# Finer pacing of the DRAM weight sums and row copies, and a split, reordered tail for the last row tile's final norm

A Trainium2 kernel in Tile, reviewed for correctness before it was run.

## The reference

~~~python
import math
import jax, jax.numpy as jnp
from jax import lax
import numpy as np
D_MODEL = 1024
BATCH = 1
SEQ = 512
DEPTH = 2
DEC_BATCH = 1
DEC_SEQ = 512
PAST_LEN = 128
N_MIXERS = 2
EXPAND = 2
D_INNER = EXPAND * D_MODEL
N_HEADS = 8
DA_HEAD_DIM = D_INNER // (2 * N_HEADS)
DA_V_DIM = 2 * DA_HEAD_DIM
DA_QK_WIDTH = 2 * N_HEADS * DA_HEAD_DIM
DA_IN = 2 * DA_QK_WIDTH + 2 * D_INNER
ROPE_THETA = 10000.0
Q_BLOCK = 128
RET_QK_DIM = D_MODEL // N_HEADS
RET_V_DIM = D_INNER // N_HEADS
RET_QK_WIDTH = N_HEADS * RET_QK_DIM
RET_IN = 2 * RET_QK_WIDTH + 2 * D_INNER
RET_CHUNK = 128
RET_ROT_BASE = 10000.0
N_ATTN_LAYERS = (DEPTH + 1) // 2
N_RET_LAYERS = DEPTH // 2
NORM_EPS = 1e-6
SUBLN_EPS = 1e-5
kernel_name = "diffattn_retnet_bidir_encoder"
def rms_norm(x, g, eps):
    xf = x.astype(jnp.float32)
    y = xf * lax.rsqrt(jnp.mean(xf * xf, axis=-1, keepdims=True) + eps)
    return (y * g.astype(jnp.float32)).astype(x.dtype)
def rotary_half(x):
    S, d = x.shape[1], x.shape[-1]
    inv = ROPE_THETA ** (-jnp.arange(0, d, 2, dtype=jnp.float32) / d)
    ang = jnp.arange(S, dtype=jnp.float32)[:, None] * inv[None, :]
    cos = jnp.cos(ang)[None, :, None, :].astype(x.dtype)
    sin = jnp.sin(ang)[None, :, None, :].astype(x.dtype)
    x1, x2 = x[..., : d // 2], x[..., d // 2:]
    return jnp.concatenate([x1 * cos - x2 * sin, x2 * cos + x1 * sin], axis=-1)
def retention_rotate(x):
    S, d = x.shape[1], x.shape[-1]
    angle = 1.0 / (RET_ROT_BASE ** jnp.linspace(0.0, 1.0, d // 2, dtype=jnp.float32))
    ang = jnp.arange(S, dtype=jnp.float32)[:, None] * angle[None, :]
    cos = jnp.cos(ang)[None, :, None, :].astype(x.dtype)
    sin = jnp.sin(ang)[None, :, None, :].astype(x.dtype)
    xp = x.reshape(*x.shape[:-1], d // 2, 2)
    x0, x1 = xp[..., 0], xp[..., 1]
    return jnp.stack([x0 * cos - x1 * sin, x1 * cos + x0 * sin], axis=-1).reshape(x.shape)
def diff_attention(h, w_in, lq1, lk1, lq2, lk2, subln_g, w_out, lambda_init):
    B, S, _ = h.shape
    proj = h @ w_in
    q, k, v, gate = jnp.split(proj, [DA_QK_WIDTH, 2 * DA_QK_WIDTH, 2 * DA_QK_WIDTH + D_INNER], axis=-1)
    q = rotary_half(q.reshape(B, S, 2 * N_HEADS, DA_HEAD_DIM)) * (DA_HEAD_DIM ** -0.5)
    k = rotary_half(k.reshape(B, S, 2 * N_HEADS, DA_HEAD_DIM))
    v = v.reshape(B, S, N_HEADS, DA_V_DIM)
    f32 = jnp.float32
    lam = (jnp.exp(jnp.sum(lq1.astype(f32) * lk1.astype(f32)))
           - jnp.exp(jnp.sum(lq2.astype(f32) * lk2.astype(f32))) + lambda_init)
    n_blk = S // Q_BLOCK
    q_blocks = q.reshape(B, n_blk, Q_BLOCK, 2 * N_HEADS, DA_HEAD_DIM).transpose(1, 0, 2, 3, 4)
    def block(qi):
        s = jnp.einsum('bqhd,bkhd->bhqk', qi, k).astype(f32)
        p = jax.nn.softmax(s, axis=-1).reshape(B, N_HEADS, 2, Q_BLOCK, S)
        a = (p[:, :, 0] - lam * p[:, :, 1]).astype(v.dtype)
        return jnp.einsum('bhqk,bkhe->bqhe', a, v)
    o = lax.map(block, q_blocks)
    o = o.transpose(1, 0, 2, 3, 4).reshape(B, S, N_HEADS, DA_V_DIM)
    o = rms_norm(o, subln_g, SUBLN_EPS) * (1.0 - lambda_init)
    o = o.reshape(B, S, D_INNER) * jax.nn.silu(gate)
    return o @ w_out
def retention_direction(q, k, v, log_g, include_diag):
    B, S, H, dk = q.shape
    dv = v.shape[-1]
    C = RET_CHUNK
    n_chunk = S // C
    dt = q.dtype
    idx = jnp.arange(C, dtype=jnp.float32)
    diff = idx[:, None] - idx[None, :]
    mask = (diff >= 0) if include_diag else (diff > 0)
    intra = jnp.where(mask[None], jnp.exp(jnp.where(mask, diff, 0.0)[None] * log_g[:, None, None]), 0.0).astype(dt)
    q_decay = jnp.exp((idx + 1.0)[:, None] * log_g[None, :]).astype(dt)
    k_decay = jnp.exp((C - 1.0 - idx)[:, None] * log_g[None, :]).astype(dt)
    chunk_decay = jnp.exp(C * log_g).astype(dt)
    def to_chunks(t):
        return t.reshape(B, n_chunk, C, H, t.shape[-1]).transpose(1, 0, 2, 3, 4)
    def step(state, inp):
        qc, kc, vc = inp
        scores = jnp.einsum('bqhd,bkhd->bhqk', qc, kc) * intra[None]
        o = (jnp.einsum('bhqk,bkhe->bqhe', scores, vc)
             + jnp.einsum('bqhd,bhde->bqhe', qc * q_decay[None, :, :, None], state))
        state = (state * chunk_decay[None, :, None, None]
                 + jnp.einsum('bkhd,bkhe->bhde', kc * k_decay[None, :, :, None], vc))
        return state, o
    state0 = jnp.zeros((B, H, dk, dv), dt)
    _, o = lax.scan(step, state0, (to_chunks(q), to_chunks(k), to_chunks(v)))
    return o.transpose(1, 0, 2, 3, 4).reshape(B, S, H, dv)
def bidir_retention(h, w_in, decay_fwd, decay_bwd, subln_g, w_out):
    B, S, _ = h.shape
    proj = h @ w_in
    q, k, v, gate = jnp.split(proj, [RET_QK_WIDTH, 2 * RET_QK_WIDTH, 2 * RET_QK_WIDTH + D_INNER], axis=-1)
    q = retention_rotate(q.reshape(B, S, N_HEADS, RET_QK_DIM))
    k = retention_rotate(k.reshape(B, S, N_HEADS, RET_QK_DIM)) * (RET_QK_DIM ** -0.5)
    v = v.reshape(B, S, N_HEADS, RET_V_DIM)
    log_g_f = -jnp.exp(decay_fwd.astype(jnp.float32))
    log_g_b = -jnp.exp(decay_bwd.astype(jnp.float32))
    o_f = retention_direction(q, k, v, log_g_f, True)
    o_b = jnp.flip(retention_direction(jnp.flip(q, 1), jnp.flip(k, 1), jnp.flip(v, 1), log_g_b, False), 1)
    o = rms_norm(o_f + o_b, subln_g, SUBLN_EPS)
    o = o.reshape(B, S, D_INNER) * jax.nn.silu(gate)
    return o @ w_out
def trunk(x, norm_g, da_w_in, da_lambda_q1, da_lambda_k1, da_lambda_q2, da_lambda_k2,
          da_subln_g, da_w_out, ret_w_in, ret_decay_fwd, ret_decay_bwd, ret_subln_g,
          ret_w_out, final_norm_g):
    for i in range(DEPTH):
        h = rms_norm(x, norm_g[i], NORM_EPS)
        j = i // N_MIXERS
        if i % N_MIXERS == 0:
            lambda_init = 0.8 - 0.6 * math.exp(-0.3 * i)
            x = x + diff_attention(h, da_w_in[j], da_lambda_q1[j], da_lambda_k1[j], da_lambda_q2[j],
                                   da_lambda_k2[j], da_subln_g[j], da_w_out[j], lambda_init)
        else:
            x = x + bidir_retention(h, ret_w_in[j], ret_decay_fwd[j], ret_decay_bwd[j],
                                    ret_subln_g[j], ret_w_out[j])
    return rms_norm(x, final_norm_g, NORM_EPS)
def setup_inputs(seed: int = 0) -> dict:
    key = jax.random.key(seed)
    ks = jax.random.split(key, 16)
    f32 = jnp.float32
    base_decay = jnp.log(-jnp.log1p(-(2.0 ** (-5.0 - jnp.arange(N_HEADS, dtype=f32)))))
    return {
        "x_prompt": jax.random.normal(ks[0], (BATCH, SEQ, D_MODEL), f32),
        "x_sample": jax.random.normal(ks[1], (DEC_BATCH, DEC_SEQ, D_MODEL), f32),
        "norm_g": 1.0 + 0.02 * jax.random.normal(ks[2], (DEPTH, D_MODEL), f32),
        "da_w_in": jax.random.normal(ks[3], (N_ATTN_LAYERS, D_MODEL, DA_IN), f32) * D_MODEL ** -0.5,
        "da_lambda_q1": 0.1 * jax.random.normal(ks[4], (N_ATTN_LAYERS, DA_HEAD_DIM), f32),
        "da_lambda_k1": 0.1 * jax.random.normal(ks[5], (N_ATTN_LAYERS, DA_HEAD_DIM), f32),
        "da_lambda_q2": 0.1 * jax.random.normal(ks[6], (N_ATTN_LAYERS, DA_HEAD_DIM), f32),
        "da_lambda_k2": 0.1 * jax.random.normal(ks[7], (N_ATTN_LAYERS, DA_HEAD_DIM), f32),
        "da_subln_g": 1.0 + 0.02 * jax.random.normal(ks[8], (N_ATTN_LAYERS, DA_V_DIM), f32),
        "da_w_out": jax.random.normal(ks[9], (N_ATTN_LAYERS, D_INNER, D_MODEL), f32) * D_INNER ** -0.5,
        "ret_w_in": jax.random.normal(ks[10], (N_RET_LAYERS, D_MODEL, RET_IN), f32) * D_MODEL ** -0.5,
        "ret_decay_fwd": base_decay[None] + 0.1 * jax.random.normal(ks[11], (N_RET_LAYERS, N_HEADS), f32),
        "ret_decay_bwd": base_decay[None] + 0.1 * jax.random.normal(ks[12], (N_RET_LAYERS, N_HEADS), f32),
        "ret_subln_g": 1.0 + 0.02 * jax.random.normal(ks[13], (N_RET_LAYERS, RET_V_DIM), f32),
        "ret_w_out": jax.random.normal(ks[14], (N_RET_LAYERS, D_INNER, D_MODEL), f32) * D_INNER ** -0.5,
        "final_norm_g": 1.0 + 0.02 * jax.random.normal(ks[15], (D_MODEL,), f32),
    }
def reference(x_prompt, x_sample, norm_g, da_w_in, da_lambda_q1, da_lambda_k1, da_lambda_q2,
              da_lambda_k2, da_subln_g, da_w_out, ret_w_in, ret_decay_fwd, ret_decay_bwd,
              ret_subln_g, ret_w_out, final_norm_g):
    y_prompt = trunk(x_prompt, norm_g, da_w_in, da_lambda_q1, da_lambda_k1, da_lambda_q2, da_lambda_k2,
                     da_subln_g, da_w_out, ret_w_in, ret_decay_fwd, ret_decay_bwd, ret_subln_g,
                     ret_w_out, final_norm_g)
    y_sample = trunk(x_sample, norm_g, da_w_in, da_lambda_q1, da_lambda_k1, da_lambda_q2, da_lambda_k2,
                     da_subln_g, da_w_out, ret_w_in, ret_decay_fwd, ret_decay_bwd, ret_subln_g,
                     ret_w_out, final_norm_g)
    return (y_prompt, y_sample)
_drawn_inputs = setup_inputs
def setup_inputs(seed=0):
    import zlib
    import numpy as np
    out = dict(_drawn_inputs(seed))
    spreads = {}
    factors = {'da_lambda_q1': 6.61, 'da_subln_g': 5.263, 'ret_subln_g': 5.626, 'final_norm_g': 2.862}
    for name, (base, spread) in spreads.items():
        noise = np.random.default_rng([zlib.crc32(name.encode()), seed]).standard_normal(out[name].shape)
        drawn = base * np.exp(spread * noise) if base else spread * noise
        out[name] = __import__('jax').numpy.asarray(drawn.astype(out[name].dtype))
    for name, factor in factors.items():
        out[name] = (out[name] * factor).astype(out[name].dtype)
    return out
~~~

## The kernel before

This version passed the check below.

Parts that the change does not touch are left out, as marked.

~~~python
import itertools
import math
from contextlib import ExitStack
import concourse.bass as bass
import concourse.tile as tile
from concourse import mybir
from concourse._compat import with_exitstack
F32 = mybir.dt.float32
F32R = mybir.dt.float32r
AF = mybir.ActivationFunctionType
ALU = mybir.AluOpType
AX = mybir.AxisListType
P = 128
S = 512
D = 1024
KT = D // P
NT = S // P
NH = 8
NG = 2
DI = 2048
SC = P ** -0.5
EPS = 1e-6
SUB_EPS = 1e-5
LAMBDA_INIT = 0.8 - 0.6 * math.exp(-0.3 * 0)
MAN = [mybir.EngineType.PE, mybir.EngineType.DVE, mybir.EngineType.Activation, mybir.EngineType.Pool,
       mybir.EngineType.SP]
ENGINES = ("PE", "ACT", "DVE", "POOL", "SP")
PASSES = ((0, 0), (0, 1), (1, 0))
WS_BUFS = [7, 7]
LEFT, LEFT1 = 2, 3
B_OF = dict(P1="B11", P2="B21", P5="T1", P6="T2", P3="B22", P7="T3", P4="T4")
B_SLOT = [dict(B11=[0, 1, 2, 3], B21=[4, 5, 6, 7], T1=[8, 9, 10, 11], T2=[14, 15, 12, 13], B22=[16, 17, 18, 19],
# ... lines 33 to 35 left out
BANK_OF = dict(P1="x", P6="x", P7="x", P4="x", P5="z", P3="z", P2="y")
OPENS = ("P1", "P5", "P2")
SEQ = ("P1", "P2", "P5", "P6", "P3", "P7", "P4")
class Buf:
    def __init__(self, plan, tag, bufs, make, at=None):
        self.tag, self.make, self.tile = tag, make, None
        self.ring = plan.rings.setdefault(tag, [])
# ... lines 43 to 55 left out
class Plan:
    WINDOW = 24
    AFTER = dict(PE=0.2, DVE=0.12, ACT=0.13, POOL=0.13, SP=0.0)
    GAP = dict(PE=0.0, DVE=0.11, ACT=0.1, POOL=0.1, SP=0.0)
    BUS = 380.0
    AHEAD = 15.0
    def __init__(self):
        self.rings, self.state, self.ops, self.places, self.holds, self.nows = {}, {}, [], [], {}, set()
    def op(self, eng, cost, fn, r=(), w=(), lands=0.0, kb=0, load=False, hold=0.0, now=False):
        n = len(self.ops)
        costs = eng if isinstance(eng, dict) else {eng: cost}
# ... lines 67 to 233 left out
):
# ... lines 235 to 239 left out
    sm = ctx.enter_context(tc.tile_pool(name="sm", bufs=1))
    cp = ctx.enter_context(tc.tile_pool(name="cp", bufs=1))
    ar = ctx.enter_context(tc.tile_pool(name="ar", bufs=1))
    wk = ctx.enter_context(tc.tile_pool(name="wk", bufs=1))
    pj = ctx.enter_context(tc.tile_pool(name="pj", bufs=1, space=bass.MemoryType.PSUM))
    sc = ctx.enter_context(tc.tile_pool(name="sc", bufs=1, space=bass.MemoryType.PSUM))
    dr = ctx.enter_context(tc.tile_pool(name="dr", bufs=1, space=bass.MemoryType.DRAM))
    SIZE = dict(ws=1024, raw=1024, st=1024, c=512, e=512, m=512, os=1024, on=256, og=256)
    places = {}
    cnt = [0]
    def view(pool, tag, i, size, shape, dt=F32):
# ... lines 251 to 255 left out
        if (tag, i) not in places:
            places[tag, i] = pool.tile([P, size], F32, tag=f"{tag}{i}", name=f"{tag}_{i}", bufs=1)
# ... lines 258 to 267 left out
    small = wk.tile([P, 1024], F32, tag="small", name="small", bufs=1)
# ... lines 269 to 277 left out
    arena = ar.tile([P, 18 * 1024 + 80], F32R, tag="arena", name="arena")
# ... lines 279 to 293 left out
    def place(name, shape, dt=F32, size=1024, pool=None):
        cnt[0] += 1
        label, n = f"b_{cnt[0]}", math.prod(shape[1:])
        def make(i):
            t = (pool or wk).tile([P, size], dt, tag=name, name=label, bufs=1)
# ... lines 299 to 306 left out
    def late_x(kind, i):
# ... lines 308 to 311 left out
        return [((lambda i=i: t[:, i * S:(i + 1) * S]), (t, i)) for i in range(2)]
    def turns(kind, shape, dt=F32):
        i = cnt_of.get(kind, 0)
        cnt_of[kind] = i + 1
        return late(kind, i % len(LATE[kind]), shape, dt)
    cnt_of = {}
    LATE = dict(q0=["raw0"], k0=["raw1"], v0=["raw2", "raw3"], aT0=["st0", "st1", "st2", "os0"], sg0=["os1"], F0=[3],
                aT1=[0, 1, 2, "os2"], k1=[4], q1=[5], v1=[6, 7], AB=[8, 9, 10], sg1=[26], F1=[27], wa=[20], wb=[21], S4=[24],
                w=[11, 14, 15, 16, 17, 18, 19, "ws5", "ws6", 25, 12, 13, 22, 23],
                AS=["ws0", "ws1", "ws2", "ws3", "ws4"], O=["m1", "m2", "m3"], rt=["e0", "e1", "e2"], out=["e3", "e4", "e5", "e6", "e7"], R=["m0", "c3"],
# ... lines 322 to 343 left out
    def os_t(dt=F32R, name="os"):
        return work("os", [P, 2, S], 3, dt, name)
    def col(n=1, tag="col", bufs=4):
        return work(tag, [P, n], bufs)
    BUFS = dict(pj=3, sc=2, o=2, tp=1, xs=1, x0=1, x1=1, y=1, z=1)
    BANKS = dict(pj=0, sc=3, o=5, tp=7, xs=3, x0=0, x1=7, y=1, z=2)
    def bank(tag, name=None):
        first = BANKS[tag]
        def make(i):
            n = first + i
            return view(pj if n < 3 else sc, "bank", n, S, [P, S])
        return Buf(plan, tag, BUFS[tag], make, lambda i: where(f"bank{first + i}"))
    def dram(shape, name):
        return dr.tile(shape, F32, tag=name, name=name)
    def run(gen):
        for _ in gen:
            pass
    def step(gen, n=1):
        for _ in range(n):
            next(gen, None)
    def act(n, fn, r, w):
        plan.op("ACT", 0.1 + 0.00083 * n, fn, r, w)
    def dve(n, fn, r, w):
        plan.op("DVE", 0.07 + 0.00104 * n, fn, r, w)
    def pool(n, fn, r, w):
        plan.op("POOL", 0.15 + 0.0024 * n, fn, r, w)
    def evac(n, out, src, scale, r, w, each=0.00115):
        def fn(e):
            if e == "ACT":
                nc.scalar.activation(out(), src(), AF.Copy, scale=scale())
            else:
                nc.vector.tensor_scalar(out(), src(), scale(), None, op0=ALU.mult)
        plan.op(dict(DVE=0.07 + each * n, ACT=0.1 + 0.00092 * n), 0, fn, r, w)
    def pe(cost, fn, r, w):
        plan.op("PE", cost, fn, r, w)
    def dma(out, in_, r, w, kb, eng=None, now=False):
        q = eng or nc.sync
        plan.op("SP" if eng is None else "ACT", 0.5, lambda: q.dma_start(out(), in_()), r, w, lands=2.0 + kb / 200.0,
                kb=kb, load=any(isinstance(k[0] if isinstance(k, tuple) else k, Buf) for k in w), now=now)
    def hi_of(n, dst, src, r, w):
        act(n, lambda: nc.scalar.copy(dst(), src()), r, w)
    def lo_of(n, dst, src, hi, r, w):
        dve(n, lambda: nc.vector.tensor_tensor(dst(), src(), hi().bitcast(F32), op=ALU.subtract), r, w)
    ident = const([P, P], "ident")
    dma(lambda: ident.t, lambda: ident_in, [], [ident], 64, nc.scalar)
    guard = const([P, 1], "guard")
    dve(4, lambda: nc.vector.memset(guard.t, 256 * SUB_EPS), [], [guard])
    mhalf = const([P, NT], "mhalf")
    dve(4, lambda: nc.vector.memset(mhalf.t, -0.5), [], [mhalf])
    gcol = const([P, 28], "gcol")
    dma(lambda: gcol[:, 0:20], lambda: gains_in, [], [gcol], 10, nc.scalar)
    for i, (lo, hi, by) in enumerate(((8, 16, math.sqrt(D)), (16, 18, 8.0 * (1.0 - LAMBDA_INIT)), (18, 20, 8.0))):
        dve(8, lambda lo=lo, hi=hi, by=by: nc.vector.tensor_scalar(
            gcol[:, lo:hi], gcol[:, lo:hi], by, None, op0=ALU.mult), [], [(gcol, i + 1)])
    def gain(layer, k):
        return gcol[:, layer * KT + k:layer * KT + k + 1]
    def load_tab(tab):
        c, s = const([P, S], "cos"), const([P, S], "sin")
# ... lines 402 to 404 left out
    Bop = {}
    def make_b(layer, source):
        def parts(name, k, hi, lo, r):
            t = slot(B_SLOT[layer][name][k], [P, 2, S])
            hi(lambda: t[:, 0, :], r, [(t, 0)])
            lo(lambda: t[:, 1, :], lambda: t[:, 0, :], r + [(t, 0)], [(t, 1)])
            Bop[name, k] = t
        def split(name, k, src, key):
            parts(name, k, lambda out, r, w: hi_of(S, out, src, r, w),
                  lambda out, hi, r, w: lo_of(S, out, src, hi, r, w), [key])
        def scaled(out, ps, scale, less, r, w):
            dve(S + 60, lambda: nc.vector.scalar_tensor_tensor(
                out(), ps.t, scale(), less(), op0=ALU.mult, op1=ALU.subtract), [ps, gcol] + r, w)
        def split_bank(name, k, ps, scale):
            parts(name, k, lambda out, r, w: plan.op(
                "ACT", 0.1 + 0.00092 * S,
                lambda: nc.scalar.activation(out(), ps.t, AF.Copy, scale=scale()), r + [gcol], w),
                lambda out, hi, r, w: scaled(out, ps, scale, lambda: hi().bitcast(F32), r[1:], w), [ps])
        def copy(out, ps, scale):
            evac(S, out[0], lambda: ps.t, scale, [ps, gcol], [out[1]])
        def sub(out, a, b):
# ... lines 426 to 458 left out
    class Unit:
        def __init__(self, w, c0, kind, done, view=None):
            self.w, self.c0, self.kind, self.done = w, c0, kind, done
            self.view = view or (lambda r, i: r[:, :, i * P:(i + 1) * P])
# ... lines 463 to 529 left out
        def eight(self):
            W = {(0, 0): "P1", (1, 0): "P0", (0, 1): "P2", (1, 1): "P4"}
# ... lines 532 to 578 left out
        def evac(self, op):
            n = 2 if self.wide else 1
            X, Z, Y = (self.banks.get(q) for q in "xzy")
# ... lines 582 to 610 left out
    def rot_done(dst, tab, scaled):
# ... lines 612 to 620 left out
        def store(g, i, r):
# ... lines 622 to 624 left out
            for j in range(2):
                dma(lambda j=j: dst[g][j, i * 64:(i + 1) * 64], lambda j=j: o[j * 64:(j + 1) * 64].bitcast(F32),
                    [o], [(dst[g], (i, j))], 256)
        def done(i, g, tiles, s, psum):
            x = tiles[0]
            if i == 0:
# ... lines 631 to 648 left out
    def gate_done(dst, gc, R=None):
        def done(i, g, tiles, s, psum):
            x = tiles[0]
            tile_ = s.get("tile", m_t)
# ... lines 653 to 665 left out
        return done
    def v_done(dst, free=None, scale=None):
        def done(i, g, tiles, s, psum):
            for u, x in enumerate(tiles):
                o = slot(next(free), [P, 2, S]) if free and i else os_t()
# ... lines 671 to 726 left out
    def norm_stats(o, sums):
# ... lines 728 to 732 left out
        pool(20, lambda: nc.gpsimd.tensor_tensor(ss.t, ss.t, guard_.t, op=ALU.add), [ss, guard_], [ss])
        pool(180, lambda: nc.gpsimd.tensor_tensor(rr.t, ss.t, mhalf[:, 0:1], op=ALU.pow), [ss, mhalf], [rr])
        return rr
    def norm_apply(o, rr):
        on = work("on", [P, 256], 2)
        act(300, lambda: nc.scalar.activation(on.t, o[:, 0:256], AF.Copy, scale=rr.t), [(o, 0), rr], [on])
        return on
    def turn_o(o, on):
        def fn():
            for e in range(2):
                nc.tensor.transpose(o[:, 256 + e * P:256 + (e + 1) * P], on[:, e * P:(e + 1) * P], ident.t)
        pe(0.22, fn, [on, ident], [(o, 1)])
    def load_qk(src, i, shift):
        t = slot(i, [P, 2, S], F32R, shift)
        dma(lambda: t.t.bitcast(F32), lambda: src[0][src[1]], [src[0]], [t], 512)
        return t
    def load_v(src, i):
        out = []
        for a in range(2):
            t = slot(i + a, [P, NT, 256], F32R, 16)
            dma(lambda a=a, t=t: t.t.bitcast(F32), lambda a=a: src[a].rearrange("p (t e) -> p t e", t=NT),
                [src], [t], 512)
            out.append(t)
        return out
    def load_sg(src):
        t = os_t(F32, "sg")
        dma(lambda: t.t, lambda: src[:], [src], [t], 512)
        return t
    xN, halves = {}, {}
    todo = []
    def fill(n):
        for _ in range(n):
            if todo:
                todo.pop(0)()
    def row_norm(g, t):
        ss, r = halves.pop((g, t)), col(1, "rsf", 4)
        pool(60, lambda: nc.gpsimd.tensor_scalar(ss[1].t, ss[1].t, ss[0].t, D * EPS, op0=ALU.add, op1=ALU.add),
             ss, [ss[1]])
        pool(200, lambda: nc.gpsimd.tensor_tensor(r.t, ss[1].t, mhalf[:, 0:1], op=ALU.pow), [ss[1], mhalf], [r])
        return r
    qk_d = {}
    v_d = {}
    g_d = {}
    for layer in range(2):
        for h in range(NH):
            for g in range(NG):
                v_d[layer, h, g] = dram([2, P, NT * 256], f"v{layer}{h}{g}")
                g_d[layer, h, g] = dram([P, 2, S], f"g{layer}{h}{g}")
                for which in range(2):
                    if layer == 0 or h % 2 == 0:
                        qk_d[layer, which, h, g] = dram([2, P, 2, S], f"qk{layer}{which}{h}{g}")
    f_d = [dram([P, 896], f"f{h}") for h in range(NH)]
    x_d = {(g, t): dram([P, D], f"x{g}{t}") for g in range(NG) for t in range(NT)}
    w1, wo1, w2, wo2 = da_w_in[0], da_w_out[0], ret_w_in[0], ret_w_out[0]
    def w_block(layer, p, e, i):
        return (wo1, wo2)[layer][p * S:(p + 1) * S, i * S:(i + 1) * S].rearrange("(h e p) c -> p h e c", h=2, e=2)[:, :, e, :]
    def dma_add(out, in_, r, w, kb, hold=5.0):
        plan.op("POOL", 1.0, lambda: nc.gpsimd.dma_start(out(), in_(), accum_op=ALU.add), r, w, lands=5.5, kb=kb, hold=hold)
    W_BLOCK = dict(P1=(0, 0), P2=(1, 0), P3=(1, 1))
    w_d = {}
    def weight_sums(layer, p, n, key):
        for op, first, then in ((("P5", (0, 0), (0, 1)), ("P6", (1, 1), "P5")),
                                (("P4", (1, 0), "P6"), ("P7", (1, 1), (0, 1))))[n]:
            t = w_d[layer, op, p] = dram([P, 2, S + 32], f"w{layer}{op}{p}")[:, :, 0:S]
            dma(lambda t=t: t, lambda first=first: w_block(layer, p, *first), [key], [t], 512, now=True)
            if isinstance(then, str):
                dma_add(lambda t=t: t, lambda then=then: w_d[layer, then, p], [w_d[layer, then, p]], [t], 512)
            else:
                dma_add(lambda t=t: t, lambda then=then: w_block(layer, p, *then), [], [t], 512)
    def half_view(r, i):
        return r.rearrange("p k (j two i) -> p k j two i", j=2, two=2)[:, :, :, i, :]
    def parity_view(r, i):
        return r.rearrange("p k (j i two) -> p k j i two", j=2, two=2)[:, :, :, :, i]
    def mixed(ropes, gates, wides, n, first):
        out = gates[:3] if first is None else gates[:1] + wides[:1] + gates[1:2]
        gates, wides = ([u for u in us if u not in out] for us in (gates, wides))
        others = [u for both in itertools.zip_longest(gates, wides) for u in both if u]
        share = -(-(len(others) - 1) // (len(ropes) // n))
        while ropes:
            out += ropes[:n] + others[:share]
            ropes, others = ropes[n:], others[share:]
        return out + others
    def units1(tab, R, rcol):
        ropes = [Unit(w1, which * DI + h * 256, "pair",
                      rot_done({g: qk_d[0, which, h, g] for g in range(NG)}, tab, which == 0), half_view)
                 for h in range(NH) for which in range(2)]
        gates = [Unit(w1, 3 * DI + h * 256, "pair", gate_done({g: g_d[0, h, g] for g in range(NG)}, 16, R))
                 for h in range(NH)]
        wides = [Unit(w1, 2 * DI + h * 256, "wide",
                      v_done({(i, g): v_d[0, h + i, g] for i in range(2) for g in range(NG)}, None, rcol))
                 for h in range(0, NH, 2)]
        return mixed(ropes, gates, wides, 2, True)
    def units2(tab2):
        ropes = [Unit(w2, which * D + h * P, "pair",
                      rot_done({g: qk_d[1, which, h, g] for g in range(NG)}, tab2, which == 1), parity_view)
                 for h in range(0, NH, 2) for which in range(2)]
        gates = [Unit(w2, 2 * D + DI + h * 256, "pair", gate_done({g: g_d[1, h, g] for g in range(NG)}, 18))
                 for h in range(NH)]
        wides = [Unit(w2, 2 * D + h * 256, "wide",
                      v_done({(i, g): v_d[1, h + i, g] for i in range(2) for g in range(NG)},
                             iter((9, 10, 11, 14)) if h == NH - 2 else None))
                 for h in range(0, NH, 2)]
        units = mixed(ropes, gates, wides, 2, None)
        last = units.index(wides[-1])
# ... lines 837 to 846 left out
    R = [Buf(plan, f"R{g}", 1, lambda i, g=g: small[:, g * 512:g * 512 + 512], lambda i, g=g: (512 * g - 1024, 512 * g - 512))
# ... lines 848 to 860 left out
    TURN = itertools.cycle(["tp", "o", "sc", "o", "sc"])
# ... lines 862 to 884 left out
    def make_b0():
        def split(name, k, x, key):
            t = slot(B_SLOT[0][name][k], [P, 2, S])
            hi_of(S, lambda: t[:, 0, :], x, [key], [(t, 0)])
            lo_of(S, lambda: t[:, 1, :], x, lambda: t[:, 0, :], [key, (t, 0)], [(t, 1)])
            Bop[name, k] = t
        def split_scaled(name, k, kg, x, key):
            t = slot(B_SLOT[0][name][k], [P, 2, S])
            act(640, lambda: nc.scalar.activation(t[:, 0, :], x(), AF.Copy, scale=gain(0, kg)), [key, gcol], [(t, 0)])
# ... lines 894 to 926 left out
        for k in range(4):
            split("T4", k, *x10[k])
            yield
    def x_source(layer, tiles, turn):
        def source(g, k):
            ps = bank(turn(g), "xtp")
            half, at = k // 4, k % 4
            xs_ = [tiles[g, t][half] for t in range(NT)]
            def fn():
                for t in range(NT):
                    nc.tensor.transpose(ps[:, t * P:(t + 1) * P], xs_[t][0]()[:, at * P:(at + 1) * P], ident.t)
            pe(0.44, fn, [ident] + [x[1] for x in xs_], [ps])
            return ps, (lambda: gain(layer, k))
        return source
    made = make_b0()
    proj = projections(first_units[1:])
    first_units[-1].z = "pj"
    begin = first_units[0].eight()
    step(made, 8)
    owed = first_units[0]
    step(begin, 4)
    step(made, 4)
    step(begin, 2)
    step(made, 4)
    x_norm(0)
    spread(0)
    for f in owed.owed[:2]:
        f()
    run(begin)
    step(proj, 1)
    x_norm(1)
    spread(1)
    for f in owed.owed[2:]:
        f()
    step(proj, 1)
    run(made)
    for n in range(NH):
        step(proj, 20)
        weight_sums(0, n // 2, n % 2, qk_d[0, 0, n // 2, 0])
        g, t = n // NT, n % NT
        dma(lambda g=g, t=t: x_d[g, t][:], lambda g=g, t=t: xs[g][0, t * P:(t + 1) * P, :], [qk_d[0, 0, n // 2, 0]],
            [x_d[g, t]], 512, now=True)
    step(proj, 7 * len(first_units) - 9 - 20 * NH - LEFT1)
    lv = os_t(F32, "lv")
    for i, l in enumerate((lq1, lk1, lq2, lk2)):
        dma(lambda i=i: lv.t.rearrange("p a s -> p (a s)")[:, i * P:(i + 1) * P],
            lambda l=l: l[0:1, :].partition_broadcast(P), [], [(lv, i)], 64)
    dec = const([P, 2, NH], "dec")
    dma(lambda: dec[:, 0, :], lambda: decay_fwd[0:1, :].partition_broadcast(P), [], [(dec, 0)], 4)
    dma(lambda: dec[:, 1, :], lambda: decay_bwd[0:1, :].partition_broadcast(P), [], [(dec, 1)], 4)
    for i in range(2):
        dve(P, lambda i=i: nc.vector.tensor_tensor(
            lv[:, 1, i * P:(i + 1) * P], lv[:, 0, 2 * i * P:(2 * i + 1) * P],
            lv[:, 0, (2 * i + 1) * P:(2 * i + 2) * P], op=ALU.mult), [lv], [(lv, 4 + i)])
    ls, neglam, lr = const([P, 2], "ls"), const([P, 1], "neglam"), const([P, 2, NH], "lr")
    dve(256, lambda: nc.vector.tensor_reduce(
        ls.t, lv[:, 1, 0:256].rearrange("p (a b) -> p a b", a=2), op=ALU.add, axis=AX.X), [(lv, 4), (lv, 5)], [ls])
    act(2, lambda: nc.scalar.activation(ls.t, ls.t, AF.Exp), [ls], [ls])
    dve(2, lambda: nc.vector.tensor_tensor(neglam.t, ls[:, 1:2], ls[:, 0:1], op=ALU.subtract), [ls], [neglam])
    dve(2, lambda: nc.vector.tensor_scalar(neglam.t, neglam.t, -LAMBDA_INIT, None, op0=ALU.add), [neglam], [neglam])
    act(16, lambda: nc.scalar.activation(lr.t, dec.t, AF.Exp), [dec], [lr])
    dve(8, lambda: nc.vector.tensor_scalar(lr[:, 0, :], lr[:, 0, :], -1.0, None, op0=ALU.mult), [lr], [lr])
    blocks = [(2 * p + i, g) for p in range(NH // 2) for g in range(NG) for i in range(2)]
    NB = len(blocks)
    tiles = [(b, t) for b in range(NB) for t in range(NT)]
    N = len(tiles)
    qk, vt, sg, oT = {}, {}, {}, {}
    st = [{} for _ in tiles]
    def fetch1(b):
        (h, g), at = blocks[b], 2 * (b % 2)
        for j in range(2):
            for which in range(2):
                qk[b, j, which] = load_qk((qk_d[0, which, h, g], j), 4 * which + at + j, 16 * which)
        vt[b] = load_v(v_d[0, h, g], 8 + at)
        sg[b] = load_sg(g_d[0, h, g])
# ... lines 1002 to 1075 left out
    def outputs(layer, xh, done):
        L = "" if layer else "1"
        W_AT = {op: i for i, op in enumerate(SEQ)}
        A_AT = dict(P5=0, P6=1, P3=2, P7=3)
        ROWS, LASTP = 2, NH // 2 - 1
# ... lines 1081 to 1094 left out
        def gate2(b, t, o, sg_):
# ... lines 1096 to 1111 left out
            if t < 3:
                return
            first = R_[b, 0]
            sums = turns("S4" + L, [P, 4, 256])
            o22 = O2[b] = turns("O" + L, [P, 2, 256], F32R)
            def vec(at, a, c, flip, r):
                if flip:
                    dve(256, lambda: nc.vector.scalar_tensor_tensor(
                        sums[:, at], a(), -1.0, c(), op0=ALU.mult, op1=ALU.subtract), r, [(sums, at)])
                else:
                    dve(256, lambda: nc.vector.tensor_tensor(sums[:, at], a(), c(), op=ALU.subtract), r, [(sums, at)])
            vec(0, lambda: raw[:, 1], lambda: raw[:, 0], False, [raw])
            vec(1, lambda: sums[:, 0], lambda: first[:, 0], True, [(sums, 0), first])
            vec(2, lambda: sums[:, 1], lambda: first[:, 1], True, [(sums, 1), first])
            vec(3, lambda: first[:, 0], lambda: raw[:, 0], False, [raw, first])
            for r in range(ROWS):
                t_ = AS[b, r] = turns("AS" + L, [P, 8, P], F32R)
                src = (lambda r=r: sums[:, :, r * P:(r + 1) * P])
                hi_of(512, lambda t_=t_: t_[:, 0:4], src, [sums], [(t_, 0)])
                lo_of(512, lambda t_=t_: t_[:, 4:8], src, lambda t_=t_: t_[:, 0:4], [sums, (t_, 0)], [(t_, 1)])
            hi_of(256, lambda: o22[:, 0], lambda: raw[:, 1], [raw], [(o22, 0)])
            lo_of(256, lambda: o22[:, 1], lambda: raw[:, 1], lambda: o22[:, 0], [raw, (o22, 0)], [(o22, 1)])
        def out2(p, g, r, op):
            two = [4 * p + 2 * g + i for i in range(2)]
            which = BANK_OF[op]
            opens = op in OPENS
            ends = not layer and (p, g) == (LASTP, 1)
            if opens:
                banks[which, r] = bank("xs" if which == "x" and ends and r else "x%d" % (r * layer) if which == "x" else which)
            ps, (hi, lo) = banks[which, r], wop[op]
            if op in ("P1", "P2"):
                A = [AB[b] for b in two]
                pick = (lambda t, u: t[:, 4 * r + 2 * u + (op == "P2")])
            elif op == "P4":
                A = [O2[b] for b in two]
                pick = (lambda t, u: t[:, u, r * P:(r + 1) * P])
            else:
                A = [AS[b, r] for b in two]
                pick = (lambda t, u: t[:, 4 * u + A_AT[op]])
            def fn():
                n = 0
                for i in range(2):
                    for u, v in PASSES:
                        nc.tensor.matmul(ps.t, pick(A[i], u), (hi, lo)[v][:, i, :], start=(opens and n == 0),
                                         stop=(n == 5), skip_group_check=True)
                        n += 1
            pe(1.38, fn, [*A, hi, lo], [ps])
            if p < LASTP:
                if (g, r) == (1, 1):
                    w_split(p + 1, op)
                evac_add(g, r, op, ps)
            else:
                evac_last(g, r, op, ps)
        def add_to(g, t, i, src, r):
            dma_add(lambda: x_d[g, t][:, i * S:(i + 1) * S], src, r, [(x_d[g, t], i)], 256)
        kept = {}
        def evac_add(g, r, op, ps):
            def copy(scale):
                c = work("c", [P, S], 3)
                act(S, lambda: nc.scalar.activation(c.t, ps.t, AF.Copy, scale=scale), [ps], [c])
                return c
            def put(c, alu, t, i):
                e = turns("out" + L, [P, S])
                dve(S, lambda: nc.vector.tensor_tensor(e.t, c.t, ps.t, op=alu), [c, ps], [e])
                add_to(g, t, i, lambda: e.t, [e])
            if op in ("P1", "P5", "P6"):
                kept[op] = copy(1.0 if op == "P1" else -1.0)
            elif op == "P2":
                put(kept["P1"], ALU.add, r, 0)
            elif op == "P3":
                put(kept["P6"], ALU.subtract, r, 1)
            elif op == "P7":
                put(kept["P5"], ALU.subtract, 2 + r, 1)
            else:
                e = turns("out" + L, [P, S])
                act(S, lambda: nc.scalar.copy(e.t, ps.t), [ps], [e])
                add_to(g, 2 + r, 0, lambda: e.t, [e])
        def half_sum(g, t, i):
            ss, jk = col(1, "ssf", 4), turns("out" if layer else "jk1", [P, S])
            x, key = xh[g, t][i]
            act(S + 120, lambda: nc.scalar.activation(jk.t, x(), AF.Square, accum_out=ss.t), [key], [jk, ss])
            halves.setdefault((g, t), []).append(ss)
            if len(halves[g, t]) == 2:
                done(g, t)
        def evac_last(g, r, op, ps):
            for t, i, alu in dict(P1=[(r, 0, ALU.add)], P2=[(r, 0, ALU.add)], P5=[(2 + r, 1, ALU.subtract)],
                                  P6=[(r, 1, ALU.subtract)], P3=[(r, 1, ALU.subtract)],
                                  P7=[(2 + r, 1, ALU.subtract)], P4=[(2 + r, 0, ALU.add)])[op]:
                x, key = xh[g, t][i]
                dve(S, lambda: nc.vector.tensor_tensor(x(), x(), ps.t, op=alu), [ps, key], [key])
                if op in ("P2", "P3", "P7", "P4"):
                    half_sum(g, t, i)
        def take_x(g):
            for n, t in enumerate((0, 2, 1, 3)):
                x = xh[g, t] = late_x("x" + L, 4 * g + n)
                for i in range(2):
                    dma(x[i][0], lambda t=t, i=i: x_d[g, t][:, i * S:(i + 1) * S], [(x_d[g, t], i)], [x[i][1]], 256)
        def owe2(p, g):
            rows = [[(r, op) for op in SEQ] for r in range(ROWS)]
            order = rows[0][:-1] + rows[1][:1] + rows[0][-1:] + rows[1][1:] if layer or (p, g) == (LASTP, 1) else rows[0] + rows[1]
            if p == LASTP:
                take_x(g)
            for r, op in order:
                todo.append(lambda r=r, op=op: out2(p, g, r, op))
        return gate2, owe2, w_split
    def at(f, i, n):
        if 0 <= i < n:
            f(i)
# ... lines 1220 to 1224 left out
    for i in range(N + 3):
        if i < LEFT1:
            step(proj)
        elif i == LEFT1:
            run(proj)
            for op in SEQ:
                w_split1(0, op)
# ... lines 1232 to 1234 left out
        at(combine, i, N)
        if i % 8 != 3 or i > N - 6:
            fill(1)
        at(transp, i - 1, N)
        if i % 8 != 2 or i > N - 6:
            fill(1)
        at(turned, i - 3, N)
        at(av, i - 2, N)
        if i < N and i % 4 == 2 and i > 4 and i // 4 + 1 < NB:
            fetch1(i // 4 + 1)
    while todo:
        fill(1)
    def decay_table(h):
        a, b = e_t("F"), e_t("F")
        dma(lambda: a[:, 0:384], lambda: dist_in[:, 0:384], [], [a], 192)
# ... lines 1250 to 1252 left out
        dve(P, lambda: nc.vector.tensor_scalar(
            mid.t, b[:, 0:P], 0.0, lr[:, 0, h:h + 1], op0=ALU.max, op1=ALU.mult), [b, lr], [mid])
        dve(P, lambda: nc.vector.tensor_scalar(
            mid2.t, b[:, 0:P], 0.0, lr[:, 1, h:h + 1], op0=ALU.min, op1=ALU.mult), [b, lr], [mid2])
        dve(P, lambda: nc.vector.tensor_tensor(mid.t, mid.t, mid2.t, op=ALU.add), [mid, mid2], [mid])
        act(384, lambda: nc.scalar.activation(a[:, 0:384], a[:, 0:384], AF.Exp, scale=lr[:, 1, h:h + 1]), [lr], [a])
        act(384, lambda: nc.scalar.activation(b[:, P:S], b[:, P:S], AF.Exp, scale=lr[:, 0, h:h + 1]), [lr], [b])
        act(P, lambda: nc.scalar.activation(b[:, 0:P], mid.t, AF.Exp), [mid], [b])
        dma(lambda: f_d[h][:, 0:384], lambda: a[:, 0:384], [a], [(f_d[h], 0)], 192)
        dma(lambda: f_d[h][:, 384:896], lambda: b.t, [b], [(f_d[h], 1)], 256)
    layer_of[0] = 1
    tab2 = [load_tab(rot_tab)] * NG
    second_units = units2(tab2)
    step(made, 4)
    proj = projections(second_units, 20)
    step(proj, 6)
    run(made)
    rest = 7 * len(second_units) - 6 - LEFT
    for h in range(NH):
        step(proj, rest // 12)
        decay_table(h)
        weight_sums(1, h // 2, h % 2, f_d[h])
    step(proj, rest - rest // 12 * NH)
    qk, vt, sg = {}, {}, {}
    Fs, aTs, os_, ons = {}, {}, {}, {}
    def fetch2(b):
        h, g = blocks[b]
        for which in range(2):
            t = qk[b, which] = late("qk"[which] + str(b % 2), 0, [P, 2, S], F32R)
            src = qk_d[1, which, h - h % 2, g]
            dma(lambda t=t: t.t.bitcast(F32), lambda src=src: src[h % 2], [src], [t], 512)
        vt[b] = []
        for a in range(2):
            t = late(f"v{b % 2}", a, [P, NT, 256], F32R)
            src = v_d[1, h, g]
            dma(lambda a=a, t=t: t.t.bitcast(F32), lambda a=a, src=src: src[a].rearrange("p (t e) -> p t e", t=NT),
                [src], [t], 512)
            vt[b].append(t)
    def fetch_sg(b):
        t = sg[b] = late(f"sg{b % 2}", 0, [P, 2, S])
        src = g_d[(1, *blocks[b])]
        dma(lambda: t.t, lambda: src[:], [src], [t], 512)
    def decay(h):
        t = Fs[h] = late(f"F{h % 2}", 0, [P, 896], F32R)
        dma(lambda: t.t.bitcast(F32), lambda: f_d[h][:], [f_d[h]], [t], 448)
    def score2(b, j):
        h, g = blocks[b]
        s = bank("sc", "s2")
        q, k = qk[b, 0], qk[b, 1]
        def fn():
            for i, (u, v) in enumerate(PASSES):
                nc.tensor.matmul(s.t, k[:, u, j * P:(j + 1) * P], q[:, v, :], start=(i == 0), stop=(i == 2))
        pe(0.69, fn, [q, k], [s])
        t1 = turns("rt", [P, S])
        F = Fs[h]
        dve(S, lambda: nc.vector.tensor_tensor(t1.t, s.t, F[:, 384 - P * j:896 - P * j].bitcast(F32), op=ALU.mult), [s, F], [t1])
        aT = late(f"aT{b % 2}", j, [P, 2, S], F32R)
        hi_of(S, lambda: aT[:, 0, :], lambda: t1.t, [t1], [(aT, 0)])
        lo_of(S, lambda: aT[:, 1, :], lambda: t1.t, lambda: aT[:, 0, :], [t1, (aT, 0)], [(aT, 1)])
        aTs[b, j] = aT
    def av2(b, t):
        o = bank("o")
        a_, v_ = [aTs[b, j] for j in range(NT)], vt[b]
        def fn():
            n = 0
            for u, v in PASSES:
                for j in range(NT):
                    nc.tensor.matmul(o[:, 0:256], a_[j][:, u, t * P:(t + 1) * P], v_[v][:, j, :],
                                     start=(n == 0), stop=(n == 11))
                    n += 1
        pe(1.37, fn, [*a_, *v_], [(o, 0)])
        os_[b, t] = o
        ons[b, t] = norm_apply(o, norm_two(o))
    def final_norm(g, t):
        r = row_norm(g, t)
        for i in range(2):
            x, key = xh[g, t][i]
            dve(S + 60, lambda i=i, x=x: nc.vector.scalar_tensor_tensor(
                x(), x(), r.t, fin[i].t, op0=ALU.mult, op1=ALU.mult), [key, r, fin[i]], [key])
            dma(lambda i=i: ys[g][0, t * P:(t + 1) * P, i * S:(i + 1) * S], x, [key], [], 256)
    xh = {}
    gate2, owe2, w_split = outputs(1, xh, final_norm)
    fetch2(0)
    fetch2(1)
    decay(0)
    fin = [const([P, S], n) for n in ("cos", "sin")]
    for i in range(2):
        dma(lambda i=i: fin[i].t,
            lambda i=i: final_norm_g.rearrange("(o n) -> o n", o=1)[0:1, i * S:(i + 1) * S].partition_broadcast(P),
            [], [fin[i]], 256)
        act(S, lambda i=i: nc.scalar.activation(fin[i].t, fin[i].t, AF.Copy, scale=math.sqrt(D)), [fin[i]], [fin[i]])
    tiles2 = [(b, t) for b in range(NB) for t in range(NT)]
    N2 = len(tiles2)
    fetch_sg(0)
    for j in range(NT):
        score2(0, j)
    for i in range(N2 + 2):
        if i < LEFT:
            step(proj)
        elif i == LEFT:
            run(proj)
            for op in SEQ:
                w_split(0, op)
        if i < N2:
            b, t = tiles2[i]
            if b + 1 < NB:
                if t == 0 and blocks[b + 1][1] == 0:
                    decay(blocks[b + 1][0])
                score2(b + 1, t)
# ... lines 1362 to 1380 left out
_INS = ['x_prompt', 'x_sample', 'da_w_in', 'da_lambda_q1', 'da_lambda_k1', 'da_lambda_q2',
        'da_lambda_k2', 'da_w_out', 'ret_w_in', 'ret_decay_fwd', 'ret_decay_bwd',
        'ret_w_out', 'final_norm_g']
_OUTS = [((1, S, D), 'float32'), ((1, S, D), 'float32')]
# ... lines 1385 to 1404 left out
def kernel(**inputs):
# ... lines 1406 to 1413 left out
    for name, a in named:
        arrays[f"in_{name}_dram"] = a
        args.append(nc.dram_tensor(f"in_{name}_dram", a.shape, _mybir.dt.from_np(a.dtype), kind="ExternalInput").ap())
    for i, (shape, dtype) in enumerate(_OUTS):
        dt = _mybir.dt.from_np(_np.dtype(dtype))
        args.append(nc.dram_tensor(f"out_{i}_dram", shape, dt, kind="ExternalOutput").ap())
# ... lines 1420 to 1425 left out
~~~

## The change

The change spreads the background DMAs that build the summed weight blocks and copy the residual rows evenly over both projection phases. Each is tied to the most recent DRAM store, so they trickle out instead of arriving in bursts. It also shortens the end of the kernel. The last output product is computed in two 256-column halves, so that its evacuation and square sums can start sooner. The last tile's second half is multiplied by the final gain early and scaled on ScalarE, and the last reciprocal root uses Sqrt plus a VectorE reciprocal instead of Pool's `pow`.

~~~diff
--- before.py
+++ after.py
@@ -377,10 +377,13 @@
     def pe(cost, fn, r, w):
         plan.op("PE", cost, fn, r, w)
     def dma(out, in_, r, w, kb, eng=None, now=False):
         q = eng or nc.sync
+        if w and not (now or isinstance(w[0][0] if isinstance(w[0], tuple) else w[0], Buf)):
+            last_store[0] = [w[0]]
         plan.op("SP" if eng is None else "ACT", 0.5, lambda: q.dma_start(out(), in_()), r, w, lands=2.0 + kb / 200.0,
                 kb=kb, load=any(isinstance(k[0] if isinstance(k, tuple) else k, Buf) for k in w), now=now)
+    last_store = [[]]
     def hi_of(n, dst, src, r, w):
         act(n, lambda: nc.scalar.copy(dst(), src()), r, w)
     def lo_of(n, dst, src, hi, r, w):
         dve(n, lambda: nc.vector.tensor_tensor(dst(), src(), hi().bitcast(F32), op=ALU.subtract), r, w)
@@ -765,8 +768,15 @@
             if todo:
                 todo.pop(0)()
     def row_norm(g, t):
         ss, r = halves.pop((g, t)), col(1, "rsf", 4)
+        if len(ss) == 3:
+            pool(60, lambda: nc.gpsimd.tensor_scalar(
+                ss[0].t, ss[0].t, ss[1].t, D * EPS, op0=ALU.add, op1=ALU.add), ss[:2], [ss[0]])
+            plan.op("ACT", 0.24, lambda: nc.scalar.activation(ss[1].t, ss[2].t, AF.Sqrt, bias=ss[0].t),
+                    [ss[0], ss[2]], [ss[1]])
+            dve(8, lambda: nc.vector.reciprocal(r.t, ss[1].t), [ss[1]], [r])
+            return r
         pool(60, lambda: nc.gpsimd.tensor_scalar(ss[1].t, ss[1].t, ss[0].t, D * EPS, op0=ALU.add, op1=ALU.add),
              ss, [ss[1]])
         pool(200, lambda: nc.gpsimd.tensor_tensor(r.t, ss[1].t, mhalf[:, 0:1], op=ALU.pow), [ss[1], mhalf], [r])
         return r
@@ -789,17 +799,20 @@
     def dma_add(out, in_, r, w, kb, hold=5.0):
         plan.op("POOL", 1.0, lambda: nc.gpsimd.dma_start(out(), in_(), accum_op=ALU.add), r, w, lands=5.5, kb=kb, hold=hold)
     W_BLOCK = dict(P1=(0, 0), P2=(1, 0), P3=(1, 1))
     w_d = {}
-    def weight_sums(layer, p, n, key):
-        for op, first, then in ((("P5", (0, 0), (0, 1)), ("P6", (1, 1), "P5")),
-                                (("P4", (1, 0), "P6"), ("P7", (1, 1), (0, 1))))[n]:
-            t = w_d[layer, op, p] = dram([P, 2, S + 32], f"w{layer}{op}{p}")[:, :, 0:S]
-            dma(lambda t=t: t, lambda first=first: w_block(layer, p, *first), [key], [t], 512, now=True)
-            if isinstance(then, str):
-                dma_add(lambda t=t: t, lambda then=then: w_d[layer, then, p], [w_d[layer, then, p]], [t], 512)
-            else:
-                dma_add(lambda t=t: t, lambda then=then: w_block(layer, p, *then), [], [t], 512)
+    SUMS = (("P5", (0, 0), (0, 1)), ("P6", (1, 1), "P5"), ("P4", (1, 0), "P6"), ("P7", (1, 1), (0, 1)))
+    def weight_sum(layer, p, n):
+        op, first, then = SUMS[n]
+        t = w_d[layer, op, p] = dram([P, 2, S + 32], f"w{layer}{op}{p}")[:, :, 0:S]
+        dma(lambda: t, lambda: w_block(layer, p, *first), last_store[0], [t], 512, now=True)
+        if isinstance(then, str):
+            dma_add(lambda: t, lambda: w_d[layer, then, p], [w_d[layer, then, p]], [t], 512)
+        else:
+            dma_add(lambda: t, lambda: w_block(layer, p, *then), [], [t], 512)
+    def take_rows(n):
+        g, t = n // NT, n % NT
+        dma(lambda: x_d[g, t][:], lambda: xs[g][0, t * P:(t + 1) * P, :], last_store[0], [x_d[g, t]], 512, now=True)
     def half_view(r, i):
         return r.rearrange("p k (j two i) -> p k j two i", j=2, two=2)[:, :, :, i, :]
     def parity_view(r, i):
         return r.rearrange("p k (j i two) -> p k j i two", j=2, two=2)[:, :, :, :, i]
@@ -959,15 +972,17 @@
     for f in owed.owed[2:]:
         f()
     step(proj, 1)
     run(made)
-    for n in range(NH):
-        step(proj, 20)
-        weight_sums(0, n // 2, n % 2, qk_d[0, 0, n // 2, 0])
-        g, t = n // NT, n % NT
-        dma(lambda g=g, t=t: x_d[g, t][:], lambda g=g, t=t: xs[g][0, t * P:(t + 1) * P, :], [qk_d[0, 0, n // 2, 0]],
-            [x_d[g, t]], 512, now=True)
-    step(proj, 7 * len(first_units) - 9 - 20 * NH - LEFT1)
+    rest = 7 * len(first_units) - 9 - LEFT1
+    for n in range(24):
+        step(proj, rest // 25)
+        if n % 3 == 2:
+            take_rows(n // 3)
+        else:
+            k = n // 3 * 2 + n % 3
+            weight_sum(0, k // 4, k % 4)
+    step(proj, rest - rest // 25 * 24)
     lv = os_t(F32, "lv")
     for i, l in enumerate((lq1, lk1, lq2, lk2)):
         dma(lambda i=i: lv.t.rearrange("p a s -> p (a s)")[:, i * P:(i + 1) * P],
             lambda l=l: l[0:1, :].partition_broadcast(P), [], [(lv, i)], 64)
@@ -1138,8 +1153,9 @@
             ends = not layer and (p, g) == (LASTP, 1)
             if opens:
                 banks[which, r] = bank("xs" if which == "x" and ends and r else "x%d" % (r * layer) if which == "x" else which)
             ps, (hi, lo) = banks[which, r], wop[op]
+            final = layer and (p, g, r, op) == (LASTP, 1, 1, "P4")
             if op in ("P1", "P2"):
                 A = [AB[b] for b in two]
                 pick = (lambda t, u: t[:, 4 * r + 2 * u + (op == "P2")])
             elif op == "P4":
@@ -1154,8 +1170,27 @@
                     for u, v in PASSES:
                         nc.tensor.matmul(ps.t, pick(A[i], u), (hi, lo)[v][:, i, :], start=(opens and n == 0),
                                          stop=(n == 5), skip_group_check=True)
                         n += 1
+            def part(c):
+                at = slice(c * 256, c * 256 + 256)
+                for i in range(2):
+                    for n, (u, v) in enumerate(PASSES):
+                        nc.tensor.matmul(ps[:, at], pick(A[i], u), (hi, lo)[v][:, i, at], start=False,
+                                         stop=(i == 1 and n == 2), skip_group_check=True)
+            if final:
+                x, key = xh[g, 3][0]
+                for c, own in enumerate(({}, {})):
+                    at = slice(c * 256, c * 256 + 256)
+                    pe(0.69, lambda c=c: part(c), [*A, hi, lo], [(ps, c)])
+                    dve(256, lambda at=at: nc.vector.tensor_tensor(x()[:, at], x()[:, at], ps[:, at], op=ALU.add),
+                        [(ps, c), key], [own])
+                    ss, jk = col(1, "ssf", 4), turns("out", [P, 256])
+                    act(376, lambda at=at, jk=jk, ss=ss: nc.scalar.activation(
+                        jk.t, x()[:, at], AF.Square, accum_out=ss.t), [own], [jk, ss])
+                    halves.setdefault((g, 3), []).append(ss)
+                done(g, 3)
+                return
             pe(1.38, fn, [*A, hi, lo], [ps])
             if p < LASTP:
                 if (g, r) == (1, 1):
                     w_split(p + 1, op)
@@ -1200,8 +1235,10 @@
                 x, key = xh[g, t][i]
                 dve(S, lambda: nc.vector.tensor_tensor(x(), x(), ps.t, op=alu), [ps, key], [key])
                 if op in ("P2", "P3", "P7", "P4"):
                     half_sum(g, t, i)
+                    if layer and (g, t, i) == (1, 3, 1):
+                        dve(S, lambda: nc.vector.tensor_tensor(x(), x(), fin[1].t, op=ALU.mult), [key, fin[1]], [key])
         def take_x(g):
             for n, t in enumerate((0, 2, 1, 3)):
                 x = xh[g, t] = late_x("x" + L, 4 * g + n)
                 for i in range(2):
@@ -1268,12 +1305,14 @@
     step(proj, 6)
     run(made)
     rest = 7 * len(second_units) - 6 - LEFT
     for h in range(NH):
-        step(proj, rest // 12)
-        decay_table(h)
-        weight_sums(1, h // 2, h % 2, f_d[h])
-    step(proj, rest - rest // 12 * NH)
+        for n in range(2):
+            step(proj, (rest - 10) // 17 + (10 if h + n == 0 else 0))
+            if n:
+                decay_table(h)
+            weight_sum(1, h // 2, h % 2 * 2 + n)
+    step(proj, rest - 10 - (rest - 10) // 17 * 2 * NH)
     qk, vt, sg = {}, {}, {}
     Fs, aTs, os_, ons = {}, {}, {}, {}
     def fetch2(b):
         h, g = blocks[b]
@@ -1326,11 +1365,15 @@
     def final_norm(g, t):
         r = row_norm(g, t)
         for i in range(2):
             x, key = xh[g, t][i]
-            dve(S + 60, lambda i=i, x=x: nc.vector.scalar_tensor_tensor(
-                x(), x(), r.t, fin[i].t, op0=ALU.mult, op1=ALU.mult), [key, r, fin[i]], [key])
-            dma(lambda i=i: ys[g][0, t * P:(t + 1) * P, i * S:(i + 1) * S], x, [key], [], 256)
+            if (g, t, i) == (1, 3, 1):
+                act(S + 120, lambda: nc.scalar.activation(x(), x(), AF.Copy, scale=r.t), [key, r], [key])
+            else:
+                dve(S + 60, lambda i=i, x=x: nc.vector.scalar_tensor_tensor(
+                    x(), x(), r.t, fin[i].t, op0=ALU.mult, op1=ALU.mult), [key, r, fin[i]], [key])
+            dma(lambda i=i: ys[g][0, t * P:(t + 1) * P, i * S:(i + 1) * S], x, [key], [], 256,
+                nc.scalar if (g, t, i) == (1, 3, 1) else None)
     xh = {}
     gate2, owe2, w_split = outputs(1, xh, final_norm)
     fetch2(0)
     fetch2(1)
~~~

## The check

The check is the build for the chip, then a run in the instruction-level simulator with its race detector on. The run must end, and the outputs must be finite and agree with the reference within bounds. The ways it can end:

A. it passes
B. a data race: two accesses to the same memory (SBUF, PSUM or DRAM) that nothing orders, a PSUM bank conflict among them
C. a semaphore race: a wait that different increments can meet, or an increment or clear that is not ordered with a wait and can change what the wait sees
D. deadlock or hang: instructions wait on each other for ever, whether the build finds the cycle, the simulator stops, or the run times out
E. NaN or inf turns up in an output or on the way
F. wrong values: finite, but they differ from the reference by more than the check allows
G. a read of memory that was never written or still holds another tile's data, or an access out of bounds
H. the build refuses the kernel: no space, an operand or instruction that the hardware rules do not allow, or a check of the builder such as low-precision accumulation
I. the chip stops the program with an error

## The review, before the run

**Pacing counts.** Layer 0 has 28 units, so `rest` = 196 − 9 − 3 = 184. The loop takes 24 × 7 = 168 steps and the tail 16, the same total as before. `k = n // 3 * 2 + n % 3` covers 0..15 once, which gives every `(p, n)` in order. `take_rows(n // 3)` covers 0..7.

Layer 1 has 20 units, so `rest` = 132: 17 + 15 × 7 = 122, then 10. `h % 2 * 2 + n` gives 0..3 for each `p`. All sums are queued before `w_split(0, op)`.

**Sum chain.** `SUMS` keeps the order P5, P6 (adds P5), P4 (adds P6), P7. The read key `w_d[layer, then, p]` is always created earlier. The dropped `t=t` defaults are harmless, because `t`, `first`, `then` and `g` are now locals of one call.

**`last_store`.** The cell is defined after `dma` but before its first call. It is replaced rather than mutated, so a list already passed on stays valid. An empty list means no dependency. The old key was also only pacing, since the sums read inputs and fresh DRAM tiles. Waiting on a store queued just before is not new: the old layer-1 call passed `f_d[h]` right after `decay_table(h)`.

**Split P4, PSUM.** P4 does not open a bank. Its `ps` is `banks["x", 1]`, already written over all 512 columns, so `start=False` in `part` accumulates correctly. Each half runs 2 × 3 matmuls over the same operands as `fn`.

PE writing columns 256..511 while DVE reads 0..255 would touch one bank. Both are views of one PSUM tile, and Tile serializes same-bank accesses within a tensor. The cost is overlap, not correctness. P7's whole-bank read precedes the part writes through the `ps` / `(ps, c)` keys.

**Split P4, SBUF.** The DVE add reads `key` but writes the token `own`. ACT's Square reads `own`. The later in-place write of `key` in `final_norm` follows the adds (they read `key`). It also follows both Squares through `r`, which is built from their `ss`. For `(3, 0)` only the load and P4 touch the tile.

**Second half.** P7 with r = 1 is the last update of `(3, 1)`; P5 comes earlier. The Square reads `key` before the multiply by `fin[1]` writes it, so the sum uses the unscaled row. ScalarE then applies `r` once, giving x·gain·r. The `x` captured without a default is from the last loop iteration, so it is the right one.

**Row norm.** `halves[(1, 3)]` gets one entry from P7. That does not reach `len == 2`, so `done` is not called early. Two more entries arrive, then an explicit `done(g, 3)`. The arithmetic is 1/sqrt(ss0 + ss1 + ss2 + D·EPS), and `fin` already carries sqrt(D). The ScalarE page advises Sqrt followed by VectorE's reciprocal rather than the Rsqrt function, which is this form. Rewriting `ss[1]` follows Pool's read of it through the keys.

**Rings.** The last group makes nine `ssf` columns over four slots. The three live at the end are allocations 7, 8 and 9, on slots 2, 3 and 0, and the earlier holders are consumed by then. `jk` at 256 columns fits a 512-column `e` place. `decay_table`'s `mid` already appears to be a narrow view of a sized place.

**Names.** `at` becomes local to `out2`, which does not call the outer `at`. `fin` is a kernel-scope name assigned before any layer-1 `out2` runs.

**Least trusted.** The `({}, {})` tokens passed as plan keys. A dict cannot be hashed, so this needs the plan's state to be keyed by identity, and that code is left out of the listing. The existing keys include DRAM tiles and sliced access patterns, which suggests identity keying. If an id were reused after the dict is freed, the result would only be an extra dependency. If keys were hashed, the build would stop.

A 0.82, B 0.03, C 0.01, D 0.03, E 0.01, F 0.04, G 0.02, H 0.03, I 0.01

Forecast: A.

## The result

The version passed the check. It also gave the right result on a Trainium2 chip.

## Which parts matter

Each of these was run through the same check:

- the change without its part at lines 1142 to 1158 (from `if op in ("P1", "P2"):`) of the kernel before: passed the check

## Why

**What the runs decide.** The full change passed, also on a chip, and passed again without the split at lines 1142 to 1158. In that second run the last P4 goes through `fn` and `evac_last`. `halves[(1, 3)]` then holds two sums and `row_norm` takes the `pow` path. So the pacing, the early gain and the ScalarE scaling also hold without the split. Neither run isolates a single line.

**The split P4 adds to a live bank.** P4 is not in `OPENS`, and `BANK_OF` gives P1, P6, P7 and P4 the same bank `"x"`. Both halves use `start=False`, and earlier matmuls have written all 512 columns, so each half adds. By the PSUM page of the Trainium skill, a starting matmul clears the written-bits of the whole bank. A `start=True` in the first half would therefore drop the earlier sum in both halves (not run).

**PE and DVE in one bank.** `part(1)` writes columns 256 to 511 of the bank whose columns 0 to 255 the first add reads. Disjoint columns do not avoid a collision. Both accesses are to one PSUM tile, and Tile orders accesses to the same bank of a tensor. The check reported no conflict. Hand-written waits by column would have left this pair open (not run).

**The token `own`.** Each half's add reads `key` and writes `own`, and the Square reads `own`. The later write of `key` in `final_norm` follows both adds, which read `key`. It follows both Squares through `r`, which is computed from their `ss`. Had the Square not listed `own`, no listed key would put it after the add; listing `key` instead would not do so, because the add only reads `key` (not run). That the plan accepts a dict as a key is shown only by the pass, since that code is left out above.

**Three sums, one root.** P7 of row 1 comes before its P4, so it appends the first entry. Two more follow, and then comes the explicit `done(g, 3)`. `row_norm` forms `ss[0] + ss[1] + D * EPS`, and the Sqrt adds `ss[2]` through its input and `ss[0]` through `bias`. The argument is at least `D * EPS`, so the reciprocal is finite. The nine `ssf` columns of the last group use four slots in turn, so the last three are distinct. Their earlier holders belong to rows whose sums `row_norm` has already taken.

**Gain once, after the square.** In `evac_last` the multiply by `fin[1]` stands after `half_sum`, whose Square reads `key`, which the multiply writes. `final_norm` then scales that half by `r.t` alone. Putting the multiply first would square the gained row. Leaving the old `scalar_tensor_tensor` in place for that half would apply the gain twice (neither was run).

**Pacing.** With 28 and 20 units the step totals stay 184 and 132: 24 × 7 + 16, and 17 + 15 × 7 + 10. `k = n // 3 * 2 + n % 3` takes 0 to 15 once each, so P5 is queued before P6 reads it, and P6 before P4. `last_store[0] = [w[0]]` replaces the list, so an operation that received the older list keeps its own dependency. The leading `if w and` matters because the output stores pass an empty `w`; without it `w[0]` would raise an IndexError (not run).

**Not settled.** No timing is shown, so whether the tail is shorter is open. The effect of the Sqrt on that tail is also open.

## On a chip

The ScalarE page of the Trainium skill measures a Sqrt table error of up to 58 ULP for inputs in [1,2). The full version also gave the right result on a Trainium2 chip; no chip run of the version without the split is shown.

## The review in hindsight

The forecast was right. The deciding steps were the trace of `halves[(1, 3)]` ("one entry from P7", then two more and an explicit `done(g, 3)`) and the finding that P4 "does not open a bank", so `start=False` adds to what is there. It also marked the dict tokens honestly as resting on code left out of the listing.

There are two small flaws. It says the ScalarE page advises "Sqrt followed by VectorE's reciprocal" and that the code "is this form". The page gives the other order: VectorE's reciprocal first, then a Sqrt ACTIVATE. The two are equal in exact arithmetic, so the forecast does not change, but the support claimed was not there. It also put no number on the Sqrt error or on the smallest argument, though `D * EPS` in `row_norm` gives that bound at once.

## What to carry to other kernels

When a product that adds to a sum already in its PSUM bank is split by columns, check that no part starts a new accumulation group, since a start clears the written-bits of the whole bank on the quadrants written, and that something orders the next part's write against the read of the earlier part. When a scale is moved ahead of a reduction's result, check that the sum reads the unscaled data first and that the later step no longer applies that scale. When a sum is cut into more pieces, count the entries that trigger the next step and the slots live at once.
